# A change to a kernel

A Trainium2 kernel in raw Bass. Each change is traced through the code before it is run; then its result is given, and at the end why.

## The inputs

From the reference program:

~~~python
D_MODEL = 1024
BATCH = 1
SEQ = 128
DEPTH = 1
DEC_BATCH = 1
DEC_SEQ = 128
PAST_LEN = 128
GRID_W = 64
HGRN_HEADS = 4
HGRN_HEAD_DIM = 128
HGRN_WIDTH = HGRN_HEADS * HGRN_HEAD_DIM
HGRN_CHUNK = 64
FOURIER_GROUPS = 4
FOURIER_GROUP_DIM = 64
FOURIER_WIDTH = FOURIER_GROUPS * FOURIER_GROUP_DIM
CONV_GROUPS = 4
CONV_WIDTH = 256
CONV_K = 3
N_BRANCHES = 3
IN_SPLITS = (HGRN_WIDTH, HGRN_WIDTH, HGRN_WIDTH, HGRN_WIDTH, HGRN_WIDTH, FOURIER_WIDTH, CONV_WIDTH, CONV_WIDTH, CONV_WIDTH, N_BRANCHES * D_MODEL)
IN_COLS = sum(IN_SPLITS)
N_EXPERTS = 64
TOP_K = 8
D_EXPERT = 256
D_SHARED = 256
ROUTED_SCALE = 2.5
ALPHA = (2 * DEPTH) ** 0.25
BETA = (8 * DEPTH) ** -0.25
LN_EPS = 1e-6
RMS_EPS = 1e-6
F_MIN = 1e-30
kernel_name = 'hybrid_hgrn2_fnet_conv_moe_diffusion_step'
F32 = jnp.float32
_drawn_inputs = setup_inputs
def setup_inputs(seed: int = 0) -> dict:
    key = jax.random.key(seed)
    ks = iter(jax.random.split(key, 32))
    def nrm(shape, scale):
        return scale * jax.random.normal(next(ks), shape, F32)
    D = D_MODEL
    return {
        'x_prompt': nrm((BATCH, SEQ, D), 1.0),
        'x_sample': nrm((DEC_BATCH, DEC_SEQ, D), 1.0),
        'c': nrm((DEC_BATCH, D), 1.0),
        'state_hgrn': nrm((DEC_BATCH, DEPTH, 2, HGRN_HEADS, HGRN_HEAD_DIM, HGRN_HEAD_DIM), 0.5),
        'c_ctx': nrm((D,), 1.0),
        'w_ada': nrm((DEPTH, D, 6 * D), D ** -0.5),
        'b_ada': nrm((DEPTH, 6 * D), 0.02),
        'w_in': nrm((DEPTH, D, IN_COLS), D ** -0.5),
        'b_gate': nrm((DEPTH, N_BRANCHES * D), 0.02),
        'hgrn_lb': nrm((DEPTH, 2, HGRN_WIDTH), 1.0),
        'hgrn_norm': 1.0 + nrm((DEPTH, HGRN_WIDTH), 0.02),
        'conv_w': nrm((DEPTH, CONV_K, CONV_WIDTH), CONV_K ** -0.5),
        'w_proj_hgrn': nrm((DEPTH, HGRN_WIDTH, D), HGRN_WIDTH ** -0.5),
        'w_proj_fourier': nrm((DEPTH, FOURIER_WIDTH, D), FOURIER_WIDTH ** -0.5),
        'w_proj_conv': nrm((DEPTH, CONV_WIDTH, D), CONV_WIDTH ** -0.5),
        'w_out': nrm((DEPTH, D, D), BETA * D ** -0.5),
        'ln1_g': 1.0 + nrm((DEPTH, D), 0.02),
        'ln1_b': nrm((DEPTH, D), 0.02),
        'ln2_g': 1.0 + nrm((DEPTH, D), 0.02),
        'ln2_b': nrm((DEPTH, D), 0.02),
        'w_router': nrm((DEPTH, D, N_EXPERTS), D ** -0.5),
        'b_router': nrm((DEPTH, N_EXPERTS), 0.01),
        'w_exp_gate': nrm((DEPTH, N_EXPERTS, D, D_EXPERT), D ** -0.5),
        'w_exp_up': nrm((DEPTH, N_EXPERTS, D, D_EXPERT), D ** -0.5),
        'w_exp_down': nrm((DEPTH, N_EXPERTS, D_EXPERT, D), BETA * D_EXPERT ** -0.5),
        'w_sh_gate': nrm((DEPTH, D, D_SHARED), D ** -0.5),
        'w_sh_up': nrm((DEPTH, D, D_SHARED), D ** -0.5),
        'w_sh_down': nrm((DEPTH, D_SHARED, D), BETA * D_SHARED ** -0.5),
    }
def setup_inputs(seed=0):
    import zlib
    import numpy as np
    out = dict(_drawn_inputs(seed))
    spreads = {}
    factors = {'state_hgrn': 8.0, 'b_gate': 3.844, 'hgrn_norm': 2.837, 'ln2_g': 2.9, 'ln2_b': 2.841}
    for name, (base, spread) in spreads.items():
        noise = np.random.default_rng([zlib.crc32(name.encode()), seed]).standard_normal(out[name].shape)
        drawn = base * np.exp(spread * noise) if base else spread * noise
        out[name] = __import__('jax').numpy.asarray(drawn.astype(out[name].dtype))
    for name, factor in factors.items():
        out[name] = (out[name] * factor).astype(out[name].dtype)
    return out
~~~

## The kernel

This version passes the check below. Parts that the changes do not touch are left out, as marked.

~~~python
from contextlib import ExitStack
import numpy as np
import concourse.bass as bass
from concourse import mybir
from concourse.alu_op_type import AluOpType as ALU
F32 = mybir.dt.float32
F32R = mybir.dt.float32r
I32 = mybir.dt.int32
U8 = mybir.dt.uint8
ACT = mybir.ActivationFunctionType
AXX = mybir.AxisListType.X
P = 128
D = 1024
KD = D // P
G = 2
TOK = G * P
# ... lines 17 to 29 left out
BANK = 512
# ... lines 31 to 34 left out
SETS = 2
JOBS = 4
QUAD = JOBS * SLOTS
PIECE = 2 * D
UP_HOMES, DOWN_HOMES = 6, 6
FIXED = 4
FIXED_SETS = 2
# ... lines 42 to 44 left out
SET_LOADS = [len(groups) for groups in SET_GROUPS]
N_SETS = len(SET_LOADS)
TURNS = N_SETS // SETS
N_LOADS = sum(SET_LOADS)
FIRST_LOAD = [sum(SET_LOADS[:s]) for s in range(N_SETS + 1)]
def ranked(at_least, at_most=JOBS):
    return sum(at_least <= n <= at_most for groups in SET_GROUPS[FIXED_SETS:] for n in groups)
def set_ranks():
    ranks = [[N_EXP - 1 - e for e in range(FIRST_LOAD[s], FIRST_LOAD[s + 1])] for s in range(FIXED_SETS)]
    at = {n: ranked(n + 1) for n in range(1, JOBS + 1)}
    for groups in SET_GROUPS[FIXED_SETS:]:
        ranks.append([])
        for n in groups:
            ranks[-1].append(at[n])
# ... lines 59 to 62 left out
JOB_ATS = [i * SLOTS for groups in SET_GROUPS for n in groups for i in range(n)]
N_JOBS = len(JOB_RANKS)
ROOM_STEPS = [(ranked(n + 1), SLOTS) for n in range(JOBS - 1, 0, -1)] + [(ranked(1), SLOTS), (N_EXP - FIXED, -2 * SLOTS)]
HALF = 2 * SLOTS
LATE_ITEMS = 64
# ... lines 68 to 75 stand in the diff
def shape_constants():
    parts = []
    def put(name, a):
        at = sum(x.shape[1] for x in parts)
        CST_COLS[name] = (at, at + a.shape[1])
        full = np.zeros((P, a.shape[1]), np.float32)
        full[:a.shape[0]] = a
        parts.append(full)
# ... lines 84 to 86 left out
    put("before", (i[:, None] < i[None, :]))
# ... lines 88 to 124 left out
CH_BYTES = KD * BANK
# ... lines 126 to 130 left out
K_HALVES = [range(0, KD // 2), range(KD // 2, KD)]
# ... lines 132 to 135 left out
CHUNKS = ([("ada", c) for c in ADA_EARLY] + MIDDLE
          + [("proj_fc", 0), ("proj_hgrn", 0), ("out", 0), ("out", 1)] + [("ada", c) for c in ADA_LAST]
          + [("shared_up", 0)])
CHUNK_NO = {c: n for n, c in enumerate(CHUNKS)}
CHUNK_DMAS = {"ada": 1, "in": 1, "proj_hgrn": 1, "proj_fc": 2, "out": 1, "shared_up": 2}
# ... lines 141 to 146 left out
PRODUCTS = ([("ada", ADA_EARLY[-1])]
# ... lines 148 to 151 left out
            + [("shared", f) for f in range(2)])
# ... lines 153 to 175 left out
SCRATCH = ([("step", s) for s in range(len(STEPS))]
# ... lines 177 to 181 left out
           + [("logits",), ("count",), ("place",), ("items",), ("rows",), ("item_rows",), ("late_before",), ("late_items",)])
# ... lines 183 to 186 left out
def schedule(steps_first):
# ... lines 188 to 201 left out
    for name in stages:
        yield "stage", name
def hybrid_layer(nc, x_prompt, x_sample, c, state_hgrn, c_ctx, w_ada, b_ada, w_in, b_gate, hgrn_lb, hgrn_norm,
                 conv_w, w_proj_hgrn, w_proj_fourier, w_proj_conv, w_out, ln1_g, ln1_b, ln2_g, ln2_b, w_router,
                 b_router, w_exp_gate, w_exp_up, w_exp_down, w_sh_gate, w_sh_up, w_sh_down,
                 table, masks, pos, y_prompt, y_sample, state_new):
    ctx = ExitStack()
    with ctx:
        def sem(name):
            return ctx.enter_context(nc.semaphore(name))
# ... lines 212 to 219 left out
        down_homes = keep("down_homes", [P, DOWN_HOMES - 1, PIECE])
# ... lines 221 to 242 left out
        ident, ones, before = con("ident"), con("ones"), con("before")
# ... lines 244 to 250 left out
        mod_row = mix("mod_row", [G, 2, BANK])
        b_ada_sb = mix("b_ada_sb", [G, 2, BANK])
        mod_a = up_homes[:, 4, 0:PIECE].rearrange("p (g d) -> p g d", g=G)
        mod_b = up_homes[:, 4, PIECE:2 * PIECE].rearrange("p (g d) -> p g d", g=G)
        h_t = down_homes[:, 4, :].rearrange("p (k t) -> p k t", k=KD)
        gates = down_homes[:, 1:4, :].rearrange("p s n -> p (s n)").rearrange("p (g b d) -> p g b d", g=G, b=NB)
        fgate, kgate = [up_homes[:, 3, n * PIECE:(n + 1) * PIECE].rearrange("p (d h t) -> p d h t", d=2, h=HEADS) for n in range(2)]
        decay = down_homes[:, 0, :].rearrange("p (d h t) -> p d h t", d=2, h=HEADS)
# ... lines 259 to 274 left out
        b_gate_sb = mix("b_gate_sb", [P, BANK])
# ... lines 276 to 302 left out
        y_hi = moe("y_hi", [P, 2, BANK], F32R)
        y_lo = moe("y_lo", [P, 2, BANK], F32R)
        put_back = moe("put_back", [P, SETS, G, P], F32R)
# ... lines 306 to 309 left out
        hid_sh = moe("hid_sh", [P, 2, TOK])
        silu_g = moe("silu_g", [P, DE])
        x_g = moe("x_g", [P, KD, SETS * QUAD])
        down_extra = moe("down_extra", [P, PIECE])
        up_extra = moe("up_extra", [P, 2 * PIECE])
        pick = moe("pick", [P, G, SETS * JOBS, SLOTS], F32R)
        h_hi = moe("h_hi", [P, G, KD, P], F32R)
# ... lines 317 to 328 stand in the diff
        score, biased, left_over, chosen, weight = [
            routing[:, (KD + 1 + G * n) * N_EXP:(KD + 1 + G * (n + 1)) * N_EXP].rearrange("p (g e) -> p g e", g=G) for n in range(5)]
        top8 = moe("top8", [P, G, TOP_K])
        total_w = moe("total_w", [P, G])
# ... lines 333 to 354 left out
        bank = [ctx.enter_context(nc.psum_tensor(f"bank{n}", [P, BANK], F32)) for n in range(8)]
        product_bank, scratch_bank, o_bank = bank[0:3], bank[3:5], bank[5:7]
        acc_bank = [bank[5], bank[6], bank[7], bank[0]]
# ... lines 358 to 386 left out
        gate_ready = sem("gate_ready")
        o_ready, square_ready, ms_ready, rms_ready = sem("o_ready"), sem("square_ready"), sem("ms_ready"), sem("rms_ready")
        a_ready = sem("a_ready")
        merged_ready = sem("merged_ready")
# ... lines 391 to 397 stand in the diff
            return bank_free[n % N_ROT], n // N_ROT + 1
        def read_out(use):
            n = SCRATCH_NO[use]
            return scratch_free[n % 2], n // 2 + 1
        def rotating(product):
            own = {("ada", ADA_LAST[1]): bank[6], ("shared", 0): bank[7], ("shared", 1): bank[0]}
# ... lines 404 to 416 left out
        mixer_done = sem("mixer_done")
# ... lines 418 to 424 left out
        down_in = [sem(f"down_in{n}") for n in range(DOWN_HOMES)]
# ... lines 426 to 440 left out
        y_done, y_hi_ready, y_lo_ready, scattered = sem("y_done"), sem("y_hi_ready"), sem("y_lo_ready"), sem("scattered")
# ... lines 442 to 444 left out
        def tok(g):
            return slice(g * P, (g + 1) * P)
        def rows8(w):
            return w.rearrange("(p k) n -> p k n", k=KD)
        def tiles(w):
            return w.rearrange("(k p) n -> p k n", p=P)
# ... lines 451 to 457 left out
        def _(sp):
            def weights(n, chunk):
# ... lines 460 to 463 left out
                cols = slice(c * BANK, (c + 1) * BANK)
                if kind == "ada":
                    sp.dma_start(by_k, rows8(w_ada[0])[:, :, cols]).then_inc(s, 16)
                elif kind == "in":
                    sp.dma_start(by_k, tiles(w_in[0])[:, :, cols]).then_inc(s, 16)
                elif kind == "proj_hgrn":
                    sp.dma_start(slot.rearrange("p (k n) -> p k n", k=HEADS), tiles(w_proj_hgrn[0])).then_inc(s, 16)
                elif kind == "proj_fc":
                    half = slot.rearrange("p (b k n) -> p b k n", b=2, k=2)
                    sp.dma_start(half[:, 0], tiles(w_proj_fourier[0])).then_inc(s, 16)
                    sp.dma_start(half[:, 1], tiles(w_proj_conv[0])).then_inc(s, 16)
                elif kind == "out":
                    sp.dma_start(by_k, tiles(w_out[0])[:, :, cols]).then_inc(s, 16)
# ... lines 477 to 480 left out
            def load_up(load, e, arrives=None, parts=(0, 1)):
                at = up_home(load)
# ... lines 483 to 485 left out
            def expert_of(load):
                if load < FIXED:
                    return N_EXP - FIXED + load
                return sp.value_load(load_expert[0:1, load:load + 1], min_val=0, max_val=N_EXP - 1)
            sp.dma_start(cond_t[:, 0, :], c_ctx.rearrange("(p k) -> p k", k=KD)).then_inc(cond_in, 16)
            sp.dma_start(cond_t[:, 1, :], c[0].rearrange("(p k) -> p k", k=KD)).then_inc(cond_in, 16)
            def first_weights(half):
                n, ks = CHUNK_NO[("in", FIRST)], K_HALVES[half]
                by_k = ring[:, ring_slot(n), :].rearrange("p (k n) -> p k n", k=KD)[:, ks.start:ks.stop]
                sp.dma_start(by_k, tiles(w_in[0])[:, ks.start:ks.stop, FIRST * BANK:(FIRST + 1) * BANK]).then_inc(first_in[half], 16)
# ... lines 496 to 499 left out
            for n, chunk in enumerate(CHUNKS):
# ... lines 501 to 505 left out
                if chunk == ("shared_up", 0):
                    sp.wait_ge(mixer_done, 4)
# ... lines 508 to 525 left out
            def load_down(load, e, arrives=None):
                at = down_home(load)
                sp.dma_start(down_home_at[at], w_exp_down[0, bass.ds(e, 1)].rearrange("a (p f) n -> p (a f n)", f=2)).then_inc(arrives or down_in[at], 16)
            def ups(loads):
                for load in loads:
                    at = up_home(load)
                    if load >= UP_HOMES:
                        sp.wait_ge(up_done, set_of(load - UP_HOMES) + 1)
                    elif at < RING:
                        sp.wait_ge(chunk_used, max(n for n in range(len(CHUNKS)) if ring_slot(n) == at) + 1)
                    elif at == RING + 1:
                        sp.wait_ge(norm_ready, 2 * G)
                    load_up(load, expert_of(load))
            def loads_of(s):
                return range(FIRST_LOAD[s], FIRST_LOAD[s + 1])
# ... lines 541 to 550 stand in the diff
                        sp.wait_ge(norm_ready, 2 * G)
# ... lines 552 to 560 stand in the diff
            sp.wait_ge(table_ready, 1)
            first = FIRST_LOAD[FIXED_SETS]
            ups([first, first + 2, first + 3, first + 1])
# ... lines 564 to 569 stand in the diff
            with sp.Fori(0, more) as t:
                e = [sp.value_load(late_expert[0:1, bass.ds(t * 2 + i, 1)], min_val=0, max_val=N_EXP - 1) for i in range(2)]
                sp.wait_ge(late_up_free, val(Count(t, 1, 1)))
                for i in range(2):
                    load_up(N_LOADS + i, e[i], late_up_in[i])
# ... lines 575 to 586 left out
            for h in range(2):
                cols = slice(h * BANK, (h + 1) * BANK)
# ... lines 589 to 593 left out
        def _(pool):
            def next_bias(n):
                if n + 1 < len(ADA_ROWS):
                    if n >= 1:
                        pool.wait_ge(*evacuated(("ada", ADA_ROWS[n - 1])))
                    load_bias(n + 1)
            def store_row(n):
                pool.wait_ge(*evacuated(("ada", ADA_ROWS[n])))
                nc.gpsimd.dma_start(mod_dram[:, n * BANK:(n + 1) * BANK], mod_row[:, n % 2, :]).then_inc(mod_stored[n % 2], 16)
            def load_bias(n):
                c = ADA_ROWS[n]
                nc.gpsimd.dma_start(b_ada_sb[:, n % 2, :], b_ada[:, c * BANK:(c + 1) * BANK].rearrange("a n -> (a n)").partition_broadcast(G)).then_inc(b_ada_in[n % 2], 16)
# ... lines 606 to 612 left out
            for what, at in schedule(True):
                if what == "stage":
                    continue
                if what == "step":
                    g, n = STEPS[at]
                    if n is not None:
# ... lines 619 to 621 left out
                        for d in range(2):
                            own = lambda t: t.rearrange("p h (m a i) -> p h m a i", a=2, i=LEVELS[n])[:, :, :, d, :]
                            nc.gpsimd.tensor_tensor(own(lev_k[:, at % 2]), own(kgate[:, d, :, tok(g)]), own(lev_e[:, at % 2]),
                                                    ALU.mult).then_inc(k_ready, 1)
                elif at[0] == "ada":
# ... lines 627 to 633 left out
                elif at[1] >= 7 and at[2] == 0:
                    if at[1] > 7:
                        pool.wait_ge(*evacuated(("in", at[1] - 1, 1)))
                    c = at[1] - 7
                    nc.gpsimd.dma_start(b_gate_sb[:, :], row(b_gate[0, c * BANK:(c + 1) * BANK])).then_inc(b_gate_in, 16)
            pool.wait_ge(merged_ready, 2 * G)
            spread(2, scale2)
            nc.gpsimd.drain().then_inc(mixer_done, 1)
# ... lines 642 to 645 left out
        def _(act):
# ... lines 647 to 664 left out
            for half in range(2):
                for n in (2 * half, 2 * half + 1):
# ... lines 667 to 673 left out
                    nc.scalar.activation(mod_part[:, n % 2], rotating(("ada", ADA_EARLY[-1]))[:, :], ACT.Copy).then_inc(
                        evacuated(("ada", c))[0] if n == len(ADA_EARLY) - 1 else early_out, 1)
                act.wait_ge(mod_ready, 2 * half + 2)
                act.wait_ge(x_turned, half + 1)
                for k in K_HALVES[half]:
                    nc.scalar.activation(h_t[:, k, tok(0)], x_turned_bank(0, half)[:, k % (KD // 2) * P:(k % (KD // 2) + 1) * P], ACT.Identity,
# ... lines 680 to 709 left out
            def stage(name):
                if name == "scan output":
# ... lines 712 to 714 left out
                    for d in range(2):
                        nc.scalar.activation(lev_e[:, d], fgate[:, d, :, tok(1)], ACT.Exp).then_inc(start_exp_ready, 1)
# ... lines 717 to 734 left out
                elif name == "fourier":
                    for d in range(2):
                        from_scratch(("state", d), state_out[:, d])
                    for d in range(2):
                        act.wait_ge(*read_out(("state", d)))
# ... lines 740 to 760 left out
            act.wait_ge(*evacuated(("in", 12, 1)))
# ... lines 762 to 770 left out
            act.drain().then_inc(mixer_done, 1)
            act.wait_ge(mixer_done, 4)
# ... lines 773 to 791 left out
            def silu_shared(f):
                act.wait_ge(product_ready, PRODUCT_NO[("shared", f)] + 1)
                if f:
                    act.wait_ge(*evacuated(("shared", f - 1)))
                nc.scalar.activation(silu_sh[:, :], rotating(("shared", f))[:, 0:TOK], ACT.Silu).then_inc(silu_sh_ready, 1)
# ... lines 797 to 803 left out
            def y_high(s):
                for h in range(2):
                    act.wait_ge(y_done, val(2 * s + h + 1))
                    need(scattered, s)
                    nc.scalar.activation(y_hi[:, h, :], y_bank[h][:, :], ACT.Copy).then_inc(y_hi_ready, 1)
# ... lines 809 to 826 left out
            def late_pass(t):
# ... lines 828 to 833 left out
                for h in range(2):
                    act.wait_ge(late_y_done, val(Count(t, 2, h + 1)))
                    nc.scalar.activation(y_hi[:, h, :], y_bank[h][:, :], ACT.Copy).then_inc(late_y_hi_ready, 1)
# ... lines 837 to 869 left out
        def _(dve):
# ... lines 871 to 926 left out
            def modulation_row(n):
# ... lines 928 to 939 left out
                ins.then_inc(evacuated(("ada", c))[0], 1)
# ... lines 941 to 948 left out
            def forget(d):
                for h in range(2):
                    dve.wait_ge(*evacuated(("in", 2 + d, h)))
# ... lines 952 to 989 left out
            def take_scores(s):
# ... lines 991 to 994 left out
                if s:
                    dve.wait_ge(*read_out(("step", s - 1)))
                nc.vector.copy_predicated(scores[:, g], mask_sb[:, m:m + 1, :].broadcast_to([P, HEADS, P]),
                                          scratch(("step", s))[:, :].rearrange("p (h t) -> p h t", h=HEADS)).then_inc(scratch_free[use % 2], 1)
            def scan_step(s):
# ... lines 1000 to 1004 left out
                if n is None:
                    nc.vector.tensor_tensor(lev_k[:, s % 2], kgate[:, 0, :, tok(g)], kgate[:, 1, :, tok(g)], ALU.add).then_inc(key_sum_ready, 1)
                else:
                    dve.wait_ge(query_exp_ready, s + 1)
                    nc.vector.tensor_tensor(lev_q[:, s % 2], q_t[:, :, tok(g)], lev_eq[:, s % 2], ALU.mult).then_inc(q_ready, 1)
            def convolution():
                for p in [("in", 5, 1), ("in", 6, 0), ("in", 6, 1)]:
                    dve.wait_ge(*evacuated(p))
# ... lines 1013 to 1025 left out
            def stage(name):
                if name == "scan output":
                    for s in range(len(STEPS) - 2, len(STEPS)):
                        take_scores(s)
                    for d in range(2):
                        dve.wait_ge(start_exp_ready, d + 1)
                        nc.vector.tensor_tensor(lev_q[:, d], q_t[:, :, tok(1)], lev_e[:, d], ALU.mult).then_inc(start_q_ready, 1)
# ... lines 1033 to 1037 left out
                    for d in range(2):
                        dve.wait_ge(end_exp_ready, d + 1)
                        nc.vector.tensor_tensor(kd_sb[:, d], kgate[:, d, :, tok(0)], lev_e[:, d], ALU.mult).then_inc(end_key_ready, 1)
# ... lines 1041 to 1053 left out
            for what, at in schedule(True):
                if what == "stage":
                    stage(at)
                elif what == "step":
                    if at == 0:
                        for h in range(2):
                            dve.wait_ge(*evacuated(("in", 0, h)))
# ... lines 1061 to 1065 left out
                elif at[1] >= 7:
# ... lines 1067 to 1075 left out
                    nc.vector.tensor_tensor(gates[:, g, b, h * BANK:(h + 1) * BANK], rotating(at)[:, :], b_gate_sb[:, :],
                                            ALU.add).then_inc(evacuated(at)[0], 1)
# ... lines 1078 to 1096 left out
            nc.vector.drain().then_inc(mixer_done, 1)
# ... lines 1098 to 1132 left out
            dve.wait_ge(mixer_done, 4)
            def hidden_shared(f):
                at = ("shared", f)
                dve.wait_ge(silu_sh_ready, f + 1)
                nc.vector.tensor_tensor(hid_sh[:, f, :], silu_sh[:, :], rotating(at)[:, TOK:2 * TOK], ALU.mult).then_inc(evacuated(at)[0], 1)
            dve.wait_ge(router_in, 32)
            dve.wait_ge(*read_out(("logits",)))
# ... lines 1140 to 1171 left out
            nc.vector.drain().then_inc(table_ready, 1)
# ... lines 1173 to 1211 left out
            def hidden(s, st):
                dve.wait_ge(silu_ready, val(s + 1))
                need(turned, s)
                nc.vector.scalar_tensor_tensor(hid[:, :], silu_g[:, :], slot_gate[:, st:st + 1], gu_bank[:, DE:2 * DE], ALU.mult, ALU.mult).then_inc(hid_ready, 1)
            def places(s, st, scatters):
                need(scattered, scatters)
                nc.vector.tensor_scalar(put_back[:, st].rearrange("p g t -> p (g t)"), con("tok_row"), slot_tok[:, st:st + 1], None, ALU.is_equal).then_inc(put_back_ready, 1)
            def y_low(s):
                for h in range(2):
                    dve.wait_ge(y_hi_ready, val(2 * s + h + 1))
                    nc.vector.tensor_tensor(y_lo[:, h, :], y_bank[h][:, :], y_hi[:, h, :].bitcast(F32), ALU.subtract).then_inc(y_lo_ready, 1)
            def late_pass(t):
# ... lines 1224 to 1230 left out
                nc.vector.tensor_scalar(put_back[:, 0].rearrange("p g t -> p (g t)"), con("tok_row"), slot_tok[:, 0:1], None, ALU.is_equal).then_inc(late_put_back_ready, 1)
# ... lines 1232 to 1235 left out
                for h in range(2):
                    dve.wait_ge(late_y_hi_ready, val(Count(t, 2, h + 1)))
                    nc.vector.tensor_tensor(y_lo[:, h, :], y_bank[h][:, :], y_hi[:, h, :].bitcast(F32), ALU.subtract).then_inc(late_y_lo_ready, 1)
# ... lines 1239 to 1256 left out
            b = awaited(("late_items",))
# ... lines 1258 to 1261 left out
            taken(("late_items",), nc.vector.tensor_copy(late_weight[:, :, :], two[:, 1]))
            nc.vector.drain().then_inc(table_ready, 1)
# ... lines 1264 to 1307 left out
        def _(pe):
            mm = nc.tensor.matmul
# ... lines 1310 to 1312 left out
            def bank_for(product):
                n = PRODUCT_NO[product]
                if n >= N_ROT:
                    pe.wait_ge(bank_free[n % N_ROT], n // N_ROT)
                return rotating(product)
# ... lines 1318 to 1322 left out
            def arrived(chunk):
                slot, full = chunk_arrived(chunk)
                pe.wait_ge(ring_in[slot], full)
                return ring[:, slot, :]
            def early_modulation(n):
# ... lines 1328 to 1336 left out
                nc.tensor.drain().then_inc(chunk_used, 1)
            def first_product(half, h):
# ... lines 1339 to 1350 left out
                if half and h:
                    nc.tensor.drain().then_inc(chunk_used, 1)
            def modulation(c):
# ... lines 1354 to 1360 left out
                nc.tensor.drain().then_inc(chunk_used, 1)
# ... lines 1362 to 1366 left out
            def w_in_product(at):
# ... lines 1368 to 1384 left out
                if h == 1:
                    nc.tensor.drain().then_inc(chunk_used, 1)
# ... lines 1387 to 1398 left out
            def stage(name):
                if name == "scan output":
# ... lines 1401 to 1405 left out
                    for g in range(G):
                        pe.wait_ge(*read_out(("step", N_LEVEL_STEPS + g)))
# ... lines 1408 to 1421 left out
                elif name == "final states":
                    for d in range(2):
                        pe.wait_ge(*read_out(("ends", d)))
                        out = scratch_for(("state", d))
                        for h in range(HEADS):
                            ins = mm(out[:, h * DK:(h + 1) * DK], kd_t[:, d, h, :], value[:, 0, h * DK:(h + 1) * DK], start=True, stop=True)
                        ins.then_inc(scratch_ready, 1)
                elif name == "fourier":
                    for g in range(G):
                        pe.wait_ge(*read_out(("four1", g)))
                    out = scratch_for(("four2",))
                    for ct in range(2):
                        for g in range(G):
                            at = out[:, ct * TOK + g * P:ct * TOK + (g + 1) * P]
                            mm(at, dft[:, 2 * P:3 * P], four_f[:, g, ct, 0:P], start=True, stop=False)
                            ins = mm(at, dft[:, 3 * P:4 * P], four_f[:, g, ct, P:2 * P], start=False, stop=True)
# ... lines 1438 to 1443 left out
            def sum_parts(n):
                if n == len(ADA_EARLY) - 1:
                    pe.wait_ge(*evacuated(("ada", ADA_EARLY[n])))
# ... lines 1447 to 1453 left out
                for ct in range(BANK // P):
                    ins = mm(out[:, ct * G:(ct + 1) * G], mod_part[:, n % 2, ct * P:(ct + 1) * P], con("row_sum"), start=True, stop=True)
# ... lines 1456 to 1481 left out
            for what, at in schedule(False):
                if what == "stage":
                    stage(at)
                elif what == "step":
                    scan_scores(at)
                elif at[0] == "ada":
                    modulation(at[1])
                elif at[1] != FIRST:
                    w_in_product(at)
            pe.wait_ge(*read_out(("four2",)))
            pe.wait_ge(conv_ready, 1)
            w_fc = arrived(("proj_fc", 0)).rearrange("p (b k n) -> p b k n", b=2, k=2)
            for b in BRANCH_ORDER:
                if b == 0:
                    nc.tensor.drain().then_inc(chunk_used, 1)
                    w_a = arrived(("proj_hgrn", 0)).rearrange("p (k n) -> p k n", k=HEADS)
                for g in range(G):
                    if b == 0:
                        pe.wait_ge(*read_out(("a", g)))
                    for h in range(2):
                        cols = slice(h * BANK, (h + 1) * BANK)
                        out = bank_for(("proj", g, h, b))
# ... lines 1504 to 1506 left out
                        for k in range(n_k):
                            ins = mm(out[:, :], left[:, k, tok(g)], right[:, k, cols], start=k == 0, stop=k == n_k - 1)
                        ins.then_inc(product_ready, 1)
            nc.tensor.drain().then_inc(chunk_used, 1)
# ... lines 1511 to 1514 left out
            for g in range(G):
                for a in range(2):
                    pe.wait_ge(*read_out(("merged", g, a)))
            nc.tensor.drain().then_inc(mixer_done, 1)
            for g in range(G):
                for h in range(2):
                    w = arrived(("out", h)).rearrange("p (k n) -> p k n", k=KD)
                    out = bank_for(("out", h, g))
                    for k in range(KD):
                        ins = mm(out[:, :], h_t[:, k, tok(g)], w[:, k, :], start=k == 0, stop=k == KD - 1)
                    ins.then_inc(product_ready, 1)
                    if g == G - 1:
                        nc.tensor.drain().then_inc(chunk_used, 1)
            for c in ADA_LAST:
                modulation(c)
            def shared_up(f, g, branches, ks=range(KD)):
                for b in branches:
                    for k in ks:
                        ins = mm(rotating(("shared", f))[:, b * TOK + g * P:b * TOK + (g + 1) * P], w_up[0][:, b, k, f * P:(f + 1) * P],
                                 h_t[:, k, tok(g)], start=k == 0, stop=k == KD - 1)
                if g == G - 1 and b == 1:
                    ins.then_inc(product_ready, 1)
            w_up = []
            for g in range(G):
                for a in range(2):
                    pe.wait_ge(*((norm_ready, G + g + 1) if a else (half_norm_ready, g + 1)))
                    turn_tiles(("h2", g, a), [h2_tok[:, g, :].rearrange("p (q k) -> p k q", k=KD)[:, k] for k in range(4 * a, 4 * a + 4)])
                if g == 0:
# ... lines 1543 to 1560 stand in the diff
                mm(out[0:N_EXP, 0:1], chosen[:, g, :], ones[:, 0:1], start=g == 0, stop=g == G - 1)
            for g in range(G):
                ins = mm(out[0:N_EXP, N_EXP:2 * N_EXP], ones[:, 0:N_EXP], chosen[:, g, :], start=g == 0, stop=g == G - 1)
            ins.then_inc(scratch_ready, 1)
            out = scratch_for(("place",))
            mm(out[:, 0:N_EXP], before, chosen[:, 0, :], start=True, stop=True)
            mm(out[:, N_EXP:2 * N_EXP], ones, chosen[:, 0, :], start=True, stop=False)
            mm(out[:, N_EXP:2 * N_EXP], before, chosen[:, 1, :], start=False, stop=True).then_inc(scratch_ready, 1)
            shared_up(0, 1, [0], K_HALVES[0])
            pe.wait_ge(listed, 1)
            out = scratch_for(("items",))
            mm(out[0:1, 0:N_LOADS], con("part_no")[0:N_EXP, :], is_load[:, :], start=True, stop=True).then_inc(scratch_ready, 1)
            pe.wait_ge(*read_out(("place",)))
# ... lines 1574 to 1577 left out
            shared_up(0, 1, [0], K_HALVES[1])
            pe.wait_ge(*read_out(("rows",)))
            out = scratch_for(("item_rows",))
            for a in range(2):
                for g in range(G):
                    i = (a * G + g) * N_JOBS
                    ins = mm(out[:, i:i + N_JOBS], rows_t[:, a, g, :], of_job[:, :], start=True, stop=True)
            ins.then_inc(scratch_ready, 1)
            shared_up(0, 1, [1])
            def slot_sums(sets_before):
                need(hid_t_ready, sets_before)
                for st in range(SETS):
                    for g in range(G):
                        ins = mm(slot_sum[:, st, :], pick[:, g, JOBS * st:JOBS * (st + 1), :].rearrange("p i s -> p (i s)").bitcast(F32), sel[:, g, st, :],
                                 start=g == 0, stop=g == G - 1)
                ins.then_inc(slot_summed, 1)
            def gather(j, sets_before):
# ... lines 1595 to 1597 left out
                for p in range(4):
# ... lines 1599 to 1602 left out
                    for u in range(2):
                        for part in (h_hi, h_lo):
                            for g in range(G):
                                ins = mm(y_bank[p % 2][:, u * SETS * QUAD:(u + 1) * SETS * QUAD], part[:, g, 2 * p + u, :], pick[:, g].rearrange("p i s -> p (i s)"),
                                         start=part is h_hi and g == 0, stop=part is h_lo and g == G - 1)
                    ins.then_inc(gathered, 1)
            def pieces(groups):
                owners = [i for i, n in enumerate(groups) for _ in range(n)]
                m = groups[0] if len(set(groups)) == 1 else 1
                for at in range(0, JOBS, m):
                    where = {} if m == JOBS else {"tile_position": (0, at * SLOTS)}
                    yield owners[at], slice(at * SLOTS, (at + m) * SLOTS), where
            def up_tiles(st, groups, loads):
                w = [up_home_at[up_home(load)].rearrange("p (b k n) -> p k b n", b=2, k=KD) for load in loads]
                for k in range(KD):
                    for i, slots, where in pieces(groups):
                        yield mm(gu_bank[slots, :].rearrange("p (b n) -> p b n", b=2),
                                 x_g[:, k, st * QUAD + slots.start:st * QUAD + slots.stop], w[i][:, k],
                                 start=k == 0, stop=k == KD - 1, **where)
            def up(s, st, gathered_turns):
                loads = range(FIRST_LOAD[s], FIRST_LOAD[s + 1])
# ... lines 1624 to 1626 left out
                for load in loads:
                    pe.wait_ge(up_in[up_home(load)], 32 * (load // UP_HOMES + 1))
                for ins in up_tiles(st, SET_GROUPS[s], loads):
# ... lines 1630 to 1639 left out
            def down_tiles(h, groups, loads):
                w = [down_home_at[down_home(load)] for load in loads]
                for f in range(2):
                    for i, slots, where in pieces(groups):
                        yield mm(y_bank[h][slots, :], hid_t[:, f, slots],
                                 w[i][:, f * D + h * BANK:f * D + (h + 1) * BANK], start=f == 0, stop=f == 1, **where)
            def down(s, free):
                loads = range(FIRST_LOAD[s], FIRST_LOAD[s + 1])
                pe.wait_ge(hid_t_ready, s + 1)
                for load in loads:
                    pe.wait_ge(down_in[down_home(load)], 16 * (load // DOWN_HOMES + 1))
                for h in range(2):
                    need(*free[h])
                    for ins in down_tiles(h, SET_GROUPS[s], loads):
# ... lines 1654 to 1668 stand in the diff
                pe.wait_ge(late_pick_ready, val(n + 1))
                for b in range(2):
                    for k in range(KD // 2):
                        for part in (h_hi, h_lo):
                            for g in range(G):
                                ins = mm(y_bank[b][:, k * QUAD:(k + 1) * QUAD], part[:, g, b * KD // 2 + k, :], pick[:, g, 0:JOBS, :].rearrange("p i s -> p (i s)"),
                                         start=part is h_hi and g == 0, stop=part is h_lo and g == G - 1)
                    ins.then_inc(late_gathered, 1)
            def late_pass(t):
                loads = [N_LOADS, N_LOADS + 1]
                for g in range(G):
                    ins = mm(slot_sum[:, 0, :], pick[:, g, 0:JOBS, :].rearrange("p i s -> p (i s)").bitcast(F32), sel[:, g, 0, :],
# ... lines 1681 to 1688 left out
                nc.tensor.drain().then_inc(late_up_free, 1)
# ... lines 1690 to 1701 left out
                nc.tensor.drain().then_inc(late_down_free, 1)
                pe.wait_ge(late_put_back_ready, val(Count(t, 1, 1)))
                pe.wait_ge(late_y_lo_ready, val(Count(t, 2, 2)))
                for g in range(G):
                    for ins in scatter_tiles(0, g):
# ... lines 1707 to 1713 left out
            def frees_late(s, home_count, freed):
                if s == set_of(N_LOADS + 1 - home_count):
                    nc.tensor.drain().then_inc(freed, 1)
# ... lines 1717 to 1720 left out
            pe.wait_ge(*evacuated(("ada", ADA_LAST[0])))
            up(0, 0, 1)
            shared_up(1, 1, [0, 1])
            nc.tensor.drain().then_inc(chunk_used, 1)
            nc.tensor.drain().then_inc(split_free, 1)
            pe.wait_ge(*evacuated(("ada", ADA_LAST[1])))
            pe.wait_ge(late_counted, 1)
            for g in range(G):
                pe.wait_ge(a_ready, g + 1)
            out = scratch_for(("late_before",))
            mm(out[0:N_EXP, 0:1], before[0:N_EXP, 0:N_EXP], n_chunks[0:N_EXP, :], start=True, stop=True)
# ... lines 1732 to 1740 stand in the diff
            mm(out[:, LATE_ITEMS:2 * LATE_ITEMS], ones[0:N_EXP, :], at_late[:, :], start=True, stop=True)
            for a in range(2):
                for g in range(G):
# ... lines 1744 to 1755 stand in the diff
                if j > 1:
                    up(2 * j - 1, 1, j)
                gather(j, 2 * j - 1)
                if j > 1:
                    scatter(2 * j - 3, 1)
                down(2 * j - 2, x_out(j + 1))
# ... lines 1762 to 1767 stand in the diff
            late_gather(0)
            up(N_SETS - 1, 1, TURNS)
            down(N_SETS - 2, [(late_x_ready, 1), (late_x_ready, 2)])
            turn_hidden(N_SETS - 1, TURNS)
# ... lines 1772 to 1775 left out
            for g in range(G):
                for ins in scatter_tiles(1, g):
# ... lines 1778 to 1782 left out
_INS = ['x_prompt', 'x_sample', 'c', 'state_hgrn', 'c_ctx', 'w_ada', 'b_ada', 'w_in', 'b_gate', 'hgrn_lb', 'hgrn_norm',
        'conv_w', 'w_proj_hgrn', 'w_proj_fourier', 'w_proj_conv', 'w_out', 'ln1_g', 'ln1_b', 'ln2_g', 'ln2_b',
        'w_router', 'b_router', 'w_exp_gate', 'w_exp_up', 'w_exp_down', 'w_sh_gate', 'w_sh_up', 'w_sh_down']
# ... lines 1786 to 1797 left out
~~~

## The check

Each version is built for the chip and then run in the instruction-level simulator with its race detector on. The run must end, and the outputs must be finite and agree with the reference within bounds. A version can fail by a data race, a semaphore race, a deadlock, NaN or inf, wrong values, a read of memory that it has not written, or a refusal by the build. The simulator fills memory that was never written with NaN and refuses most reads of bytes that still belong to an earlier tile.

## Change 1, to the kernel above

~~~diff
--- before.py
+++ after.py
@@ -68,8 +68,13 @@
 LATE_CHUNKS = (TOK + HALF - 1) // HALF
 def up_home(load):
     return (3, 5, 0, 1, 4, 2)[load % UP_HOMES]
+SHARED_SET = 7
+SHARED_AT = FIRST_LOAD[SHARED_SET]
+def down_no(load):
+    return load + (load >= SHARED_AT)
 def down_home(load):
-    return (load + 1) % DOWN_HOMES
+    return (down_no(load) + 1) % DOWN_HOMES
+SHARED_HOME = (SHARED_AT + 1) % DOWN_HOMES
 def set_of(load):
     return next(s for s in range(N_SETS) if load < FIRST_LOAD[s + 1])
 CST_COLS = {}
@@ -317,12 +322,12 @@
         h_lo = moe("h_lo", [P, G, KD, P], F32R)
         sel = moe("sel", [P, G, SETS, JOBS + 1])
         silu_sh = moe("silu_sh", [P, TOK])
-        shared_down = down_homes[:, 0, :].rearrange("p (k n) -> p k n", k=2)
         up_home_at = [up_homes[:, n, :] for n in range(UP_HOMES - 1)] + [up_extra[:, :]]
         last_home = up_home_at[up_home(N_LOADS - 1)]
         gate2 = last_home[:, 0:PIECE].rearrange("p (g d) -> p g d", g=G)
         ln2_rows = [last_home[:, PIECE + n * D:PIECE + (n + 1) * D] for n in range(2)]
         down_home_at = [down_homes[:, 0, :], down_extra[:, :]] + [down_homes[:, n, :] for n in range(1, 5)]
+        shared_down = down_home_at[SHARED_HOME].rearrange("p (k n) -> p k n", k=2)
         routing = x_g[:, :, :].rearrange("p k s -> p (k s)")
         w_rt = routing[:, 0:KD * N_EXP].rearrange("p (k e) -> p k e", k=KD)
         b_rt = routing[:, KD * N_EXP:(KD + 1) * N_EXP]
@@ -391,7 +396,7 @@
         ln1_in = sem("ln1_in")
         state_stored = sem("state_stored")
         silu_sh_ready = sem("silu_sh_ready")
-        shared_down_in, shared_down_used = sem("shared_down_in"), sem("shared_down_used")
+        shared_down_used = sem("shared_down_used")
         dve_step, act_step = sem("dve_step"), sem("act_step")
         def evacuated(product):
             n = PRODUCT_NO[product]
@@ -541,10 +546,13 @@
             def downs(loads):
                 for load in loads:
                     at = down_home(load)
-                    if load >= DOWN_HOMES:
-                        sp.wait_ge(y_done, 2 * (set_of(load - DOWN_HOMES) + 1))
+                    before = down_no(load) - DOWN_HOMES
+                    if before == SHARED_AT:
+                        sp.wait_ge(shared_down_used, 1)
+                    elif before >= 0:
+                        sp.wait_ge(y_done, 2 * (set_of(before - (before > SHARED_AT)) + 1))
                     elif at == 0:
-                        sp.wait_ge(shared_down_used, 1)
+                        sp.wait_ge(mixer_done, 4)
                     elif at == DOWN_HOMES - 1:
                         sp.wait_ge(split_free, 1)
                     elif at == 2:
@@ -552,9 +560,11 @@
                     elif at > 2:
                         sp.wait_ge(h_lo_ready, G)
                     load_down(load, expert_of(load))
+            def shared_down_load():
+                sp.wait_ge(y_done, 2 * (set_of(SHARED_AT - DOWN_HOMES) + 1))
+                sp.dma_start(shared_down, tiles(w_sh_down[0])).then_inc(down_in[SHARED_HOME], 16)
             load_up(1, expert_of(1), parts=[1])
             ups([2])
-            sp.dma_start(shared_down, tiles(w_sh_down[0])).then_inc(shared_down_in, 16)
             downs([0])
             ups([3])
             downs([1, 2, 3])
@@ -564,6 +574,8 @@
             downs([first])
             for s in range(FIXED_SETS + 1, N_SETS):
                 ups(loads_of(s)[s == FIXED_SETS + 1:])
+                if s - 1 == SHARED_SET:
+                    shared_down_load()
                 downs(loads_of(s - 1)[s == FIXED_SETS + 1:])
             downs(loads_of(N_SETS - 1))
             more = late_set_count(sp)
@@ -1543,18 +1555,16 @@
                     pe.wait_ge(router_in, 32)
                     pe.wait_ge(a_ready, 1)
                 else:
-                    shared_up(1, 0, [0], K_HALVES[0])
+                    bank_for(("shared", 0))
+                    w_up.append(arrived(("shared_up", 0)).rearrange("p (b k n) -> p b k n", b=2, k=KD))
+                    shared_up(0, 0, [0])
                 for k in range(KD):
                     if k % (KD // 2) == 0:
                         pe.wait_ge(*read_out(("h2", g, 2 * k // KD)))
                     ins = mm(scratch(("logits",))[:, g * N_EXP:(g + 1) * N_EXP], h_t[:, k, tok(g)], w_rt[:, k, :], start=k == 0, stop=k == KD - 1)
-                if g == 0:
-                    bank_for(("shared", 0))
-                    w_up.append(arrived(("shared_up", 0)).rearrange("p (b k n) -> p b k n", b=2, k=KD))
-                    shared_up(0, 0, [0, 1])
             ins.then_inc(scratch_ready, 1)
-            shared_up(1, 0, [0], K_HALVES[1])
-            shared_up(1, 0, [1])
+            shared_up(0, 0, [1])
+            shared_up(1, 0, [0, 1])
             pe.wait_ge(chosen_ready, 1)
             out = scratch_for(("count",))
             for g in range(G):
@@ -1654,15 +1664,15 @@
                         pass
                     ins.then_inc(y_done, 1)
                 frees_late(s, DOWN_HOMES, late_down_free)
-            def scatter_tiles(st, g):
+            def scatter_tiles(st, g, first=False):
                 for h in range(2):
                     for y in (y_hi, y_lo):
-                        yield mm(acc_bank[2 * g + h][:, :], put_back[:, st, g, :], y[:, h, :], start=False, stop=True, skip_group_check=True)
+                        yield mm(acc_bank[2 * g + h][:, :], put_back[:, st, g, :], y[:, h, :], start=first and y is y_hi, stop=True, skip_group_check=True)
             def scatter(s, st):
                 pe.wait_ge(put_back_ready, s + 1)
                 pe.wait_ge(y_lo_ready, 2 * s + 2)
                 for g in range(G):
-                    for ins in scatter_tiles(st, g):
+                    for ins in scatter_tiles(st, g, s == 0):
                         pass
                 ins.then_inc(scattered, 1)
             def late_gather(n):
@@ -1732,9 +1742,6 @@
             mm(out[0:1, 1:2], n_chunks[0:N_EXP, :], ones[0:N_EXP, 0:1], start=True, stop=True).then_inc(scratch_ready, 1)
             turn_hidden(0, 1)
             up(1, 1, 1)
-            for f in range(2):
-                pe.wait_ge(*evacuated(("shared", f)))
-            pe.wait_ge(shared_down_in, 16)
             pe.wait_ge(late_listed, 1)
             out = scratch_for(("late_items",))
             mm(out[0:1, 0:LATE_ITEMS], con("part_no")[0:N_EXP, :], of_late[:, :], start=True, stop=True)
@@ -1744,12 +1751,17 @@
                     i = (2 + a * G + g) * LATE_ITEMS
                     ins = mm(out[:, i:i + LATE_ITEMS], rows_t[:, a, g, :], of_late[:, :], start=True, stop=True)
             ins.then_inc(scratch_ready, 1)
-            for g, h in ((0, 0), (1, 0), (1, 1), (0, 1)):
-                if (g, h) == (0, 1):
-                    pe.wait_ge(*read_out(("late_items",)))
-                for f in range(2):
-                    ins = mm(acc_bank[2 * g + h][:, :], hid_sh[:, f, tok(g)], shared_down[:, f, h * BANK:(h + 1) * BANK], start=f == 0, stop=f == 1)
-            nc.tensor.drain().then_inc(shared_down_used, 1)
+            def shared_product():
+                pe.wait_ge(down_in[SHARED_HOME], 16 * (SHARED_AT // DOWN_HOMES + 1))
+                for g in range(G):
+                    for h in range(2):
+                        for f in range(2):
+                            mm(acc_bank[2 * g + h][:, :], hid_sh[:, f, tok(g)], shared_down[:, f, h * BANK:(h + 1) * BANK],
+                               start=False, stop=True, skip_group_check=True)
+                nc.tensor.drain().then_inc(shared_down_used, 1)
+            for f in range(2):
+                pe.wait_ge(*evacuated(("shared", f)))
+            pe.wait_ge(*read_out(("late_items",)))
             for m in mod_stored:
                 pe.wait_ge(m, 16 * len(ADA_ROWS) // 2)
             for j in range(1, TURNS):
@@ -1762,6 +1774,8 @@
                 turn_hidden(2 * j - 1, j + 1)
                 up(2 * j, 0, j + 1)
                 scatter(2 * j - 2, 0)
+                if 2 * j - 1 == SHARED_SET:
+                    shared_product()
                 down(2 * j - 1, y_out(2 * j - 2))
                 turn_hidden(2 * j, j + 1)
             scatter(N_SETS - 3, 1)
~~~

### Trace

1. The diff, hunk by hunk.
   - Constants: `SHARED_SET = 7`, `SHARED_AT`, `down_no`, a shifted `down_home`, `SHARED_HOME`.
   - Buffers: `shared_down` moves from `down_homes[:, 0, :]` to `down_home_at[SHARED_HOME]`.
   - Semaphores: `shared_down_in` goes.
   - SP `downs`: the reuse waits are recomputed through `down_no`, and home 0 first waits on `mixer_done`.
   - SP: `shared_down_load` is added and the early load removed.
   - SP loop: the shared load comes before the downs of set 7.
   - PE logits: the `shared_up` calls are reordered (banks 7 and 0).
   - PE scatter: `start=` is set for set 0 in `acc_bank` (banks 5, 6, 7, 0).
   - PE: the early shared product is removed, and `shared_product` runs before `down(7)` with `start=False`.

2. The new view. `shared_down` is a [P, 2048] home seen as [P, 2, 1024]. `PIECE = 2 * D` = 2048, and `tiles(w_sh_down[0])` is [128, 2, 1024]. Every entry of `down_home_at` has 2048 fp32, so the shapes agree and no space is added.

3. `shared_up` order. At g=1 the else branch calls `bank_for(("shared", 0))`, appends `w_up`, and then runs `shared_up(0, 0, [0])`. It reads `h_t` of tok(0), whose copies were waited for by `read_out(("h2", 0, ·))` in the g=0 logits. `w_up[0]` exists before its first use. Each (b, g) block is 128 columns with its own first `start`, and blocks of one bank are issued one after another, never nested. After the loop, `ins` is still the last logits matmul, because the `ins` inside `shared_up` is local. `product_ready` still rises for f=0 in `shared_up(0, 1, [1])` and then for f=1. This hunk holds.

4. Does the first accumulation start cleanly without the early product? For j=1 the `scatter(2 * j - 3, 1)` is guarded by `j > 1`, so `scatter(0, 0)` comes first. For each of the four banks, y_hi has `start=True` over 128 partitions × 512 columns, then y_lo adds. PSUM bits are set over that whole bank by the write. Later scatters and `shared_product` use `start=False` and add, as the Trainium skill's PSUM page describes for set bits. The four banks do not share a group.

5. Bank ownership before that first scatter. Banks 7 and 0 were the shared products; the loop `pe.wait_ge(*evacuated(("shared", f)))` is kept. Bank 6 was `ADA_LAST[1]`, and `pe.wait_ge(*evacuated(("ada", ADA_LAST[1])))` stands earlier. `read_out(("late_items",))` is kept before the turns. Bank 5's earlier readers lie partly in omitted lines; the printed `a_ready` waits remain.

6. Can the SP and PE block each other? In iteration s=8 the SP issues `ups(8)`, then the shared load after `y_done` of the set owning load SHARED_AT−6, then `downs(7)`. The PE at j=4 runs `up(8)`, `scatter(6, 0)`, `shared_product()`, `down(7)`. Its needs are issued in that order. The load that displaces the shared weights is SHARED_AT+5 (`down_no` − 6 == SHARED_AT), and waits for `shared_down_used`, raised before `down(7)`. No cycle appears.

7. Reuse waits in `downs`. With d = `down_no(load)`, the earlier occupant is d−6. Below SHARED_AT that is load d−6, above it load d−7; the code writes `before - (before > SHARED_AT)`. That matches. Home 0 is first used by load 5 and now waits for `mixer_done` 4, which covers `decay`.

8. Arrival counts on the PE side. Position d is the (d // 6 + 1)-th DMA into its home, so its arrival takes `down_in` to 16·(d // 6 + 1). `shared_product` waits for `16 * (SHARED_AT // DOWN_HOMES + 1)`, where d = SHARED_AT, so it is right. What does `down` wait for? Its line lies outside every hunk:
   `pe.wait_ge(down_in[down_home(load)], 16 * (load // DOWN_HOMES + 1))`.
   The home now comes from `down_no(load)`, while the count still comes from `load`.

9. With numbers. Before SHARED_AT, d = load and both agree. From SHARED_AT on, d = load + 1.
   - load = 6k: d // 6 = k, the wait asks 16(k+1). Correct.
   - load = 6k+4: d = 6k+5, still k. Correct.
   - load = 6k+5: d = 6k+6, home (6k+7) % 6 = 1. It is the (k+2)-th arrival there, value 16(k+2), but the wait asks 16(k+1).

   Example: load 29 has d = 30 and home 1. Home 1 received positions 0, 6, 12, 18, 24, 30, so 96 is needed. The wait asks 16·(4+1) = 80, already met by position 24.

10. Does such a load exist? `SET_GROUPS` is left out. `shared_product` at set 7 leaves sets 7 onward. At most four loads a set puts SHARED_AT at 24 or less when the fixed sets hold 4. The planned load list serves most of 64 experts, and any six consecutive loads contain one with load % 6 == 5. The exact list is unseen, but it very likely includes several.

11. Might another wait cover the gap? The other loads of the same set wait on other homes' semaphores. Those DMAs share SP's queue, but where they were issued before this load's DMA, their full counts do not show that it has landed. `up_in` waits likewise concern other DMAs. The SP's `y_done` wait keeps the new write behind the old reader, but does not put the new reader behind the write. So where load 6k+5 is the last of its set, nothing printed orders the matmul's read of `down_extra` (home 1) after its DMA write. The wait is met by a complete older increment, so this is an unordered read and write of SBUF.

12. Late loads. Positions N_LOADS+1 and N_LOADS+2 displace loads N_LOADS−6 and N_LOADS−5, and `frees_late` uses the set of N_LOADS−5, so that holds. The late arrival waits are omitted.

13. Weighing. Accumulation, banks and queue order close. The stale count in `down` asks home 1 for one arrival too few for every load 6k+5 past SHARED_AT. The race detector should report the DMA write against the PE read. Wrong values would be the consequence if timing exposed it, but the race comes first.

Verdict before the run: it fails with a data race (chance of passing: 5 in 100).

### Result

The version failed with a data race.

~~~text
RaceCondition: Single-core race (core 0)
READ(down_extra) without proper synchronization with prior op WRITE(down_extra) that updates down_in1 to 96, but this READ only waited on down_in1 >= 80. The prior op is SDMA packets on HWDGE queue of SP (qSPDynamicHW) engines 0,1,2,3,4,5,6,7,8,9,10,11,12,13,14,15 (#139 on engine 0).
Prior Instruction I-969 :  SP DMACopy out=[dt.float32@down_extra_set:[[2048, 128], [1, 2048]], R64[SP_bcreg0_lo:SP_bcreg0_hi]] in=[dt.float32@in_w_exp_down_set:R[SP_tmp_967][[2048, 128], [1, 2048]], R64[SP_bcreg0_lo:SP_bcreg0_hi]] queue=qSPDynamicHW mode=Copy oob_is_err=True cce_op=AluOpType.bypass single_packet=False ant_dge_precooked=True  update:S[down_in1]+=16
Current Instruction I-5994 :  PE Matmult out=[dt.float32@bank3_set+49152:[[512, 32], [1, 512]]] in=[dt.float32@down_extra_set:[[2048, 128], [1, 512]], dt.float32@hid_t_set+96:[[256, 128], [1, 32]]] start_tensor_calc=True stop_tensor_calc=False tile_size=(128, 32) tile_position=(0, 96) 
~~~

## Why change 1 failed

Another version passed the same check. Against the failing version:

~~~diff
--- before.py
+++ after.py
@@ -1657,7 +1657,7 @@
                 loads = range(FIRST_LOAD[s], FIRST_LOAD[s + 1])
                 pe.wait_ge(hid_t_ready, s + 1)
                 for load in loads:
-                    pe.wait_ge(down_in[down_home(load)], 16 * (load // DOWN_HOMES + 1))
+                    pe.wait_ge(down_in[down_home(load)], 16 * (down_no(load) // DOWN_HOMES + 1))
                 for h in range(2):
                     need(*free[h])
                     for ins in down_tiles(h, SET_GROUPS[s], loads):
~~~

`down_home` now rotates by `down_no(load)`, which is `load + 1` from `SHARED_AT` on, because the shared weights take one turn in the homes. In `down`, the wait still counts by the bare load: `16 * (load // DOWN_HOMES + 1)`.

For load 29, `down_no` is 30 and the home is 31 % 6 = 1, `down_extra`. Positions 0, 6, 12, 18, 24 and 30 land there, so its own DMA takes `down_in1` to 96. The wait asks 16·(4+1) = 80, which the previous arrival already meets. These are the message's two numbers: I-969 writes `down_extra` from `in_w_exp_down`, and I-5994 reads it after only 80.

Hunk 1 of the repair replaces the count with `down_no(load) // DOWN_HOMES + 1`, giving 96. This cures the fault, since each matmul then waits for its own home's full arrival.

The deciding rule comes from the code and the message: where a reader relies on a wait on its own DMA's semaphore, that wait must ask for the count that this DMA produces. The Trainium skill's DMA page says that completion is not FIFO per issuing engine and that only the full increment shows the data has landed. A chip would therefore be exposed too: the matmul could read the previous tenant's or partly written weights (not run).

The trace in hindsight. Steps 8 and 9 decided it: the stale count, home 1, and 96 needed against 80 asked for load 29, exactly as reported. Step 10 rested on the left-out `SET_GROUPS` and on a guess about the load list; the message settles that load 29 exists, since the write to 96 and its reader are both named. Step 11's doubt, whether another wait orders the pair, is closed by the detector's report. The omitted readers of bank 5 in step 5 and the omitted late arrival waits in step 12 are not settled by the failing run; the repaired version passes the check without touching them.

To carry over. When a change inserts an extra tenant into a rotation of buffers, check that the home index, the reuse wait and the arrival count all use the same shifted number, including consumer waits outside the diff.
